# A change to a kernel

A Trainium2 kernel in Tile. Each change is traced through the code before it is run; then its result is given, and at the end why.

## The inputs

From the reference program:

~~~python
D_MODEL = 1024
BATCH = 1
SEQ = 1024
DEPTH = 1
DEC_BATCH = 1
DEC_SEQ = 32
PAST_LEN = 2048
CHUNK = 64
N_META = 16
D_CONV = 512
CONV_WIDTH = 31
N_HEADS = 8
N_KV_HEADS = 2
HEAD_DIM = 64
D_ATTN = N_HEADS * HEAD_DIM
D_KV = N_KV_HEADS * HEAD_DIM
WINDOW = 128
WIN_CHUNKS = WINDOW // CHUNK
N_BUCKETS = 32
MAX_DISTANCE = 256
D_FF = 2816
FFN_CONV_WIDTH = 3
D_IN = 2 * D_CONV + D_ATTN + 2 * D_KV
EPS = 1e-6
NEG_INF = -1e30
kernel_name = 'hymba_conformer_swa_sink_stream_step'
_drawn_inputs = setup_inputs
def setup_inputs(seed: int = 0) -> dict:
    key = jax.random.key(seed)
    ks = jax.random.split(key, 24)
    def nrm(k, shape, s):
        return jax.random.normal(k, shape, jnp.float32) * s
    win = min(WINDOW, PAST_LEN)
    return {
        'x_prompt': nrm(ks[0], (BATCH, SEQ, D_MODEL), 1.0),
        'x_sample': nrm(ks[1], (DEC_BATCH, DEC_SEQ, D_MODEL), 1.0),
        'cache_k_meta': nrm(ks[2], (DEPTH, DEC_BATCH, N_META, N_KV_HEADS, HEAD_DIM), 1.0),
        'cache_v_meta': nrm(ks[3], (DEPTH, DEC_BATCH, N_META, N_KV_HEADS, HEAD_DIM), 1.0),
        'cache_k_win': nrm(ks[4], (DEPTH, DEC_BATCH, win, N_KV_HEADS, HEAD_DIM), 1.0),
        'cache_v_win': nrm(ks[5], (DEPTH, DEC_BATCH, win, N_KV_HEADS, HEAD_DIM), 1.0),
        'state_conv_a': nrm(ks[6], (DEPTH, DEC_BATCH, CONV_WIDTH - 1, D_CONV), 0.5),
        'state_conv_ffn': nrm(ks[7], (DEPTH, DEC_BATCH, FFN_CONV_WIDTH - 1, D_FF), 0.5),
        'meta_tokens': nrm(ks[8], (N_META, D_MODEL), 1.0),
        'rel_bias_table': nrm(ks[9], (N_BUCKETS, N_HEADS), 0.5),
        'norm_mix': 1.0 + nrm(ks[10], (DEPTH, D_MODEL), 0.05),
        'w_in': nrm(ks[11], (DEPTH, D_MODEL, D_IN), D_MODEL ** -0.5),
        'conv_dw_w': nrm(ks[12], (DEPTH, CONV_WIDTH, D_CONV), CONV_WIDTH ** -0.5),
        'conv_dw_b': nrm(ks[13], (DEPTH, D_CONV), 0.01),
        'conv_ln_g': 1.0 + nrm(ks[14], (DEPTH, D_CONV), 0.05),
        'conv_ln_b': nrm(ks[15], (DEPTH, D_CONV), 0.01),
        'attn_sinks': nrm(ks[16], (DEPTH, N_HEADS), 1.0),
        'w_out': nrm(ks[17], (DEPTH, D_CONV + D_ATTN, D_MODEL), (D_CONV + D_ATTN) ** -0.5),
        'norm_ffn': 1.0 + nrm(ks[18], (DEPTH, D_MODEL), 0.05),
        'w_up': nrm(ks[19], (DEPTH, D_MODEL, 2 * D_FF), D_MODEL ** -0.5),
        'ffn_dw_w': nrm(ks[20], (DEPTH, FFN_CONV_WIDTH, D_FF), FFN_CONV_WIDTH ** -0.5),
        'ffn_dw_b': nrm(ks[21], (DEPTH, D_FF), 0.01),
        'w_down': nrm(ks[22], (DEPTH, D_FF, D_MODEL), D_FF ** -0.5),
        'norm_final': 1.0 + nrm(ks[23], (D_MODEL,), 0.05),
    }
def setup_inputs(seed=0):
    import zlib
    import numpy as np
    out = dict(_drawn_inputs(seed))
    spreads = {}
    factors = {'conv_dw_b': 6.566, 'conv_ln_b': 8.0, 'attn_sinks': 8.0, 'ffn_dw_b': 8.0}
    for name, (base, spread) in spreads.items():
        noise = np.random.default_rng([zlib.crc32(name.encode()), seed]).standard_normal(out[name].shape)
        drawn = base * np.exp(spread * noise) if base else spread * noise
        out[name] = jnp.asarray(drawn.astype(out[name].dtype))
    for name, factor in factors.items():
        out[name] = (out[name] * factor).astype(out[name].dtype)
    return out
~~~

## The kernel

This version passes the check below. Parts that the changes do not touch are left out, as marked.

~~~python
import math
from contextlib import nullcontext
import numpy as np
import concourse.bacc as bacc
import concourse.bass as bass
import concourse.tile as tile
from concourse import mybir
from concourse.bass_utils import run_bass_kernel_spmd
F32 = mybir.dt.float32
F32R = mybir.dt.float32r
AF = mybir.ActivationFunctionType
ALU = mybir.AluOpType
PSUM = bass.MemoryType.PSUM
DRAM = bass.MemoryType.DRAM
P = 128
D = 1024
KD = D // P
NMETA = 16
SEQ = 1024
NPR = NMETA + SEQ
NS = 32
T = NPR + NS
CHUNK = 64
# ... lines 24 to 27 left out
DFF = 2816
NF = DFF // P
GF = 2
NG = NF // GF
FW = 3
# ... lines 33 to 38 left out
H0 = NMETA - 4
OB = ((H0, 336 - H0), (336, 384), (720, 352))
# ... lines 41 to 44 left out
AW = (336 - H0, 384, ACCW - 720)
# ... lines 46 to 79 left out
AH = (1, 2, 1, 3, 5, 4, 5)
AG = (('00', '02'), ('h',), ('l',), ('10',), ('12',))
AT = (1, 8)
AT2 = 13
AFE = (0, 3, 18, 19)
GXW = FW - 1 + NPR + FW - 1 + NS
GOW = GXW - (FW - 1)
GS = NPR + FW - 1
MW = NMETA + 1
SEG = 3 * CHUNK
SCW = SEG + MW
KW = SEQ + MW * (-(-SEQ // SEG))
NPRE = 10
# ... lines 93 to 98 stand in the diff
SQB = ((1, 7), (2, 7), (2, 7))
SQD = ((0, 7), (2, 7), (2, 7))
RM = ((27, 31, 41), (45, 48, 53), (56, 59, 63))
VR = 16
BW = SEG + 2 * NMETA
SSW = 128 + NS + NMETA + 1
def _offsets(sizes):
    out, at = {}, 0
    for name, n in sizes:
        out[name] = (at, n)
        at += n
    return out, at
# ... lines 111 to 117 stand in the diff
        return nc.dram_tensor(name, shape, F32, kind="ExternalOutput").ap()
    xT = din("xT", P, KD, T)
    win = din("win", 14, P, KD, P)
    woa = din("woa", 8, P, 4, P)
    woc = din("woc", 8, P, 4, P)
    wup = din("wup", NF, 2, P, KD, P)
    wdn = din("wdn", KD, P, NF, P)
    prm = din("prm", P, NPRM)
    cst = din("cst", P, 4, P)
    oh = din("oh", NB, LINE)
    tab = din("tab", NB, 8)
    snk = din("snk", 8)
    g3r = din("g3r", D)
# ... lines 131 to 134 left out
    yT = dout("yT", P, KD, T - NMETA)
# ... lines 136 to 144 left out
    cfo = dout("cfo", P, NF, 4)
    with tile.TileContext(nc, schedule_with_timeline_sim=True) as tc:
        with tc.tile_pool(name="cons", bufs=1) as cp, tc.tile_pool(name="wp", bufs=2) as wp, \
                tc.tile_pool(name="xp", bufs=1) as xp, tc.tile_pool(name="dr", bufs=1, space=DRAM) as dp:
            body(nc, tc, cp, wp, xp, dp, locals())
    return nc
def body(nc, tc, cp, wp, xp, dp, io):
# ... lines 152 to 155 left out
    def pool(name, side):
        cm = tc.tile_pool(name=name, bufs=1, side=side, reuse_waits="tile")
# ... lines 158 to 160 left out
    def new(pl, name, *shape, dt=F32):
        return pl.tile([P, *shape], dt, tag=name, name=name)
# ... lines 163 to 166 left out
    stout = cp.tile([P, NF, 4], F32, tag="stout", name="stout")
    def pcol(name, i):
        o, _ = PRM[name]
# ... lines 170 to 177 left out
    rbt = new(xp, "rb", T)
# ... lines 179 to 181 left out
    for z, name, b in ((HI, "hi", 0), (HI, "hi", 2), (LO, "lo", 2), (HI, "hi", 1), (LO, "lo", 1), (LO, "lo", 0)):
        z[b] = new(ph, f"{name}{b}", KD, TB[b][1], dt=F32R)
    cC, pc = pool("acc", "left")
    acc = new(pc, "acc", NCV, ACCW)
    cG, pg = pool("glu", "left")
    glu = new(pg, "glu", NCV, EXTW)
    def flat(v):
        return v.rearrange("p a b -> p (a b)")
    def wload(src, dma_lo=False, dst=None):
        raw = wp.tile([P, 1024], F32, tag="raw", name="raw")
        nc.sync.dma_start(raw, src)
        hi, lo = dst or (wp.tile([P, 1024], F32R, tag="whi", name="whi"),
                         wp.tile([P, 1024], F32R, tag="wlo", name="wlo"))
        nc.scalar.copy(hi, raw)
        if dma_lo:
            nc.scalar.activation(lo, raw, AF.Copy, scale=-1.0)
            nc.gpsimd.dma_start(lo, raw, accum_op=ALU.add)
        else:
            nc.vector.tensor_tensor(out=lo, in0=raw, in1=hi.bitcast(F32), op=ALU.subtract)
        return hi, lo
    def wraw(src):
        raw = wp.tile([P, 1024], F32, tag="raw", name="raw")
        nc.sync.dma_start(raw, src)
        return raw
    def wsplit(raw, dst=None, dve=False):
        hi, lo = dst or (wp.tile([P, 1024], F32R, tag="whi", name="whi"),
                         wp.tile([P, 1024], F32R, tag="wlo", name="wlo"))
        nc.scalar.copy(hi, raw)
        if dve:
            nc.vector.tensor_tensor(out=lo, in0=raw, in1=hi.bitcast(F32), op=ALU.subtract)
        else:
            nc.scalar.activation(lo, raw, AF.Copy, scale=-1.0)
            nc.gpsimd.dma_start(lo, raw, accum_op=ALU.add)
        return hi, lo
    def split(hi, lo, src):
        nc.scalar.copy(hi, src)
        nc.vector.tensor_tensor(out=lo, in0=src, in1=hi.bitcast(F32), op=ALU.subtract)
    def mm3(ps, ks, whi, wlo, xhi, xlo, first=True, last=True):
# ... lines 220 to 224 left out
    def rms_steps(sums, c, div, R, root=False):
        parts = sums if isinstance(sums, list) else [sums]
        n = parts[0].shape[-1]
        subs = list(range(0, n - P, P)) + [n - P]
        ns = len(subs)
        fold = root and ns < 3
        ss = R[:, 400:400 + ns]
        v, t, r = (stat[:, c + ns * i:c + ns * i + ns] for i in range(3))
        if root:
            r = rootr[:, :ns]
        for i, at in enumerate(subs):
            for j, z in enumerate(parts):
                nc.tensor.matmul(ss[:, i:i + 1], z[:, at:at + P], ones[:, 0:1], start=j == 0, stop=j == len(parts) - 1)
        if root:
            nc.scalar.activation(r, ss, AF.Sqrt, scale=1.0 / div, bias=eps)
        nc.vector.tensor_scalar(out=v, in0=ss, scalar1=1.0 / div, scalar2=EPS, op0=ALU.mult, op1=ALU.add)
        if root:
            nc.vector.reciprocal(r, r)
        else:
            nc.gpsimd.tensor_tensor(out=r, in0=v, in1=mhalf[:, :ns], op=ALU.pow)
        nc.vector.scalar_tensor_tensor(out=t, in0=r, scalar=-0.5, in1=r, op0=ALU.mult, op1=ALU.mult)
        nc.vector.tensor_tensor(out=t, in0=t, in1=v, op=ALU.mult)
        if not fold:
            nc.vector.scalar_tensor_tensor(out=r, in0=t, scalar=1.5, in1=r, op0=ALU.add, op1=ALU.mult)
# ... lines 249 to 256 left out
        for i, at in enumerate(subs):
# ... lines 258 to 266 left out
        nc.scalar.activation(hi, x, AF.Copy, scale=g)
        nc.vector.scalar_tensor_tensor(out=lo, in0=x, scalar=g, in1=hi.bitcast(F32), op0=ALU.mult, op1=ALU.subtract)
    diag = [cp.tile([P, P], F32, tag=f"diag{i}", name=f"diag{i}") for i in range(4)]
    cPS = tc.tile_pool(name="psA", bufs=1, space=PSUM, reuse_waits="tile")
    pa = cPS.__enter__()
    spots = []
    def mmt():
        if spots:
            return pa.tile([P, 512], F32, tag=spots[-1], name=spots.pop())
        return pa.tile([P, 512], F32, tag="mm", name="mm", bufs=3)
# ... lines 277 to 283 left out
    for b, (t0, n) in enumerate(TB):
        if b == 0:
            pre = [[wp.tile([P, 1024], F32 if t == "raw" else F32R, tag=t, name=t) for t in ("raw", "whi", "wlo")]
                   for c in range(2)]
        for k in range(0, KD, 2):
            if b == 0 and k % 4 == 0:
                for c in range(2):
                    raw, hi, lo = (z[:, k * P:k * P + 512] for z in pre[c])
# ... lines 292 to 294 left out
        if b == 0:
            pre = [z[1:] for z in pre]
# ... lines 297 to 306 left out
        for _ in range(2):
# ... lines 308 to 363 left out
    def chain_taps(n):
        for _ in range(n):
# ... lines 366 to 369 left out
            at = T - (a1 - a0)
# ... lines 371 to 385 left out
        with tc.high_priority(offset=-1000000):
# ... lines 387 to 400 left out
    def bias_setup():
# ... lines 402 to 408 left out
        line = pa.tile([P, 512], F32, tag="s2", name="line", bufs=2)
# ... lines 410 to 416 left out
        t2 = acc[:, 2, 0:4 * BW]
# ... lines 418 to 422 left out
        t3 = acc[:, 3, :]
# ... lines 424 to 457 left out
        for i in range(3):
            at = i * CHUNK + NMETA
# ... lines 460 to 483 left out
    slot = [0]
# ... lines 485 to 487 left out
        ps = mmt()[:, :n]
# ... lines 489 to 498 left out
    def in_evac(c, b, ps):
# ... lines 500 to 530 left out
        else:
# ... lines 532 to 538 left out
            at = 0
            if b == 0:
                qput(qm[:, q, H0:], H0, NMETA)
                at = NMETA
# ... lines 543 to 564 left out
        while pend and pend[0][1] in ready:
# ... lines 566 to 572 left out
        for ps in in_mm(b, w, lead(c, b)):
# ... lines 574 to 587 left out
    def v_rows():
# ... lines 589 to 592 left out
        for dst, off, cs in ((va, 0, [[0]] + [range(i, min(i + 4, NCH)) for i in range(1, NCH, 4)]),
                             (vb, 128, [[1]] + [range(i, min(i + 4, NCH)) for i in range(2, NCH, 4)])):
            for cc in cs:
                vt = pa.tile([P, 512], F32, tag="s2", name="vt", bufs=2)
                for i, c in enumerate(cc):
                    at, n = window(c)
# ... lines 599 to 608 left out
        for ps in zip(*(in_mm(b, pre[c]) for c, b in step)):
# ... lines 610 to 618 left out
    raws = []
# ... lines 620 to 622 left out
    def take(dst=None, dve=False):
# ... lines 624 to 641 left out
    for _ in bias_steps:
        pass
    for _ in vr:
# ... lines 645 to 651 left out
    for f in (SEQ - 128, SEQ - 64):
        at = f + MW * (f // SEG + 1)
# ... lines 654 to 826 left out
    def after_glu():
# ... lines 828 to 835 left out
        for step in AG:
            for op in step:
                if op == "h":
                    raw = raws.pop(0)
                    hi, lo = (wp.tile([P, 1024], F32R, tag=t, name=t) for t in ("whi", "wlo"))
# ... lines 841 to 855 left out
    def ah_mm(m2, i, b):
        hi, lo = woav[m2][i]
        ps = mmt()[:, :OB[b][1]]
# ... lines 859 to 883 left out
    for _ in range(PF):
# ... lines 885 to 902 left out
        for _ in range(min(FILL[i], left)):
# ... lines 904 to 921 left out
    for _ in later:
        pass
    for _ in ahs:
# ... lines 925 to 927 left out
    def ln(b):
# ... lines 929 to 943 left out
        for p in range(1, NCV):
            nc.vector.tensor_tensor(out=zs[0], in0=zs[0], in1=zs[p], op=ALU.add)
        yield LNW[2]
        rms = rms_steps(zs[0], 27 + (b % 2) * 9, DCONV, mu)
        next(rms)
        squared.append(b)
        yield LNW[3]
        next(rms)
        yield LNW[4]
        R = next(rms)
        for p in range(NCV):
            nc.vector.tensor_tensor(out=a[p], in0=a[p], in1=R, op=ALU.mult)
        yield LNW[5]
        for p in range(NCV):
            nc.scalar.activation(a[p], a[p], AF.Silu, scale=pcol("lg", p), bias=pcol("lb", p))
        yield LNW[6]
        while not CVH:
            yield 1
        for p in range(NCV):
            with tc.high_priority(offset=-1000000) if b else nullcontext():
                for lo_, hi_, o in pieces(b, 0, SOFF, OB):
                    split(CVH[b][:, p, lo_:hi_], CVL[b][:, p, lo_:hi_], acc[:, p, o:o + hi_ - lo_])
# ... lines 966 to 969 left out
    ticks, begun, due = [0], [], []
    def tick():
        ticks[0] += 1
        for b, g in enumerate(lns):
            if len(due) == b:
                if ticks[0] < LN0 or begun and ticks[0] < begun[-1] + LNS or any(t[0] <= b for t in tapq):
                    return
                begun.append(ticks[0])
                due.append(ticks[0])
            if ticks[0] >= due[b]:
                due[b] = ticks[0] + next(g, 1000)
    whl, wres, squared, CVH, CVL = {}, [], [], [], []
    def open_cv():
# ... lines 983 to 985 left out
        for b, (t0, n) in enumerate(OB):
            CVH.append(new(pd, f"cvh{b}", 4, n, dt=F32R))
            CVL.append(new(pd, f"cvl{b}", 4, n, dt=F32R))
        for m in range(2):
            wres.append((new(pd, f"wrh{m}", 1024, dt=F32R), new(pd, f"wrl{m}", 1024, dt=F32R)))
    groups = [(m2, i, b) for m2 in range(2) for b in (1, 2) for i in range(2)]
    groups += [(2, i, b) for i in range(2) for b in range(3)] + [(3, i, b) for b in range(3) for i in range(2)]
    for g, (m2, i, b) in enumerate(groups):
        if m2 not in woav:
            woav[m2] = halves(woas.pop(0))
        for k, ps in enumerate(ah_mm(m2, i, b)):
# ... lines 997 to 1008 left out
    if not CVH:
        taps(1e9)
        while len(squared) < 3:
# ... lines 1012 to 1018 left out
    BH = new(ph, "bh", KD, T - H0, dt=F32R)
    BL = new(ph, "bl", KD, T - H0, dt=F32R)
    rbg = new(ph, "rbg", GXW)
    nc.gpsimd.memset(rbg[:, GS:GS + 2], 1.0)
    xd = dp.tile([P, KD, T - H0], F32, tag="xd", name="xd")
    yd = dp.tile([NF, P, T], F32, tag="yd", name="yd")
    yq = dp.tile([2, P, 7, 2, 4, DN], F32, tag="yq", name="yq")
    def conv_half(b, rms):
        t0, n = OB[b]
        at = t0 - H0
        for i, m in enumerate(2 * h + j for h in WOC for j in range(2)):
            hi, lo = whl[m // 2][m % 2]
            ps = mmt()[:, :n]
            for k in range(4):
                mm3(ps, [k], lambda k: hi[:, k, :], lambda k: lo[:, k, :], lambda k: CVH[b][:, k, :],
                    lambda k: CVL[b][:, k, :], k == 0, k == 3)
                tick()
            nc.vector.tensor_tensor(out=X[b][:, m, :], in0=X[b][:, m, :], in1=ps, op=ALU.add)
            sq_sum(X[b][:, m, :], rb[b][:, :n], acc[:, i % 4, t0:t0 + n], i, nc.gpsimd)
            gsplit(BH[:, m, at:at + n], BL[:, m, at:at + n], X[b][:, m, :], pcol("g2", m))
            if i % 2:
                nc.sync.dma_start(xd[:, m - 1:m + 1, at:at + n], X[b][:, m - 1:m + 1, :])
            if rms and i in RS:
                next(rms)
        for _ in rms or ():
            pass
    def rms2(b, pl, tag):
        R = pl.tile([P, 512], F32, tag=tag, name="R", bufs=2)
        rms = rms_steps(rb[b][:, :OB[b][1]], (b % 2) * 9, D, R)
        for _ in range(2):
            next(rms)
            yield
        z = next(rms)
        for lo_, hi_, o in pieces(b, FW - 1, GS, OB):
            nc.scalar.copy(rbg[:, o:o + hi_ - lo_], z[:, lo_:hi_])
        yield
    for b in range(3):
        for _ in lns[b]:
# ... lines 1057 to 1059 left out
    close(cG)
    close(cC)
    cT, pt_ = pool("t", "left")
    THI = [new(pt_, f"th{p}", 3, 4, n, dt=F32R) for p, n in enumerate(PNS)]
    TLO = [new(pt_, f"tl{p}", 3, 4, n, dt=F32R) for p, n in enumerate(PNS)]
    gx0 = new(pt_, "gx0", GXW)
    cR, pr = pool("tr", "left")
    traw = [new(pr, f"traw{i}", 3 * PNS[0]) for i in range(3)]
    hraw = [new(pr, f"hraw{i}", PNS[0]) for i in range(2)]
    t4s = [rbt[:, 0:4 * PNS[0]], new(pr, "t4", 4 * PNS[1])]
    close(cPS)
    with tc.tile_pool(name="psB", bufs=1, space=PSUM, reuse_waits="tile") as pf:
        def mmt():
# ... lines 1073 to 1079 stand in the diff
        free = []
        def hilo(hi, lo, raw):
            nc.scalar.copy(hi, raw)
            nc.vector.tensor_tensor(out=lo, in0=raw, in1=hi.bitcast(F32), op=ALU.subtract)
        def kv(z):
            return z.rearrange("p (a b) -> p a b", b=P)
        def up_src(f, u):
            return d.wup[f, u].rearrange("p a b -> p (a b)")
        def up_srcs(f):
            return up_src(f, 0), up_src(f, 1)
        class Up:
            pass
        ups = {}
# ... lines 1093 to 1122 stand in the diff
                      6: (kv(h12)[:, 4:8], kv(l12)[:, 4:8]), 7: (kv(h34)[:, 0:4], kv(l34)[:, 0:4]),
                      3: (kv(h34)[:, 4:8], kv(l34)[:, 4:8])}
            yield
        def form(q, p, n, e=0):
            a = PAT[p] - H0 + (q in (3, 4)) * PNS[p]
            if q < 5:
                k = 4 * (q in (2, 3))
                return BH[:, k:k + 4, a - e:a + n], BL[:, k:k + 4, a - e:a + n]
            return THI[p][:, q - 5, :, :n], TLO[p][:, q - 5, :, :n]
        def product(ps, q, p, key, n, first, e):
            hi, lo = ups[key].prod[q]
            xh, xl = form(q, p, n, e)
            for j in range(4):
                for w, x, i in ((hi, xh, 0), (hi, xl, 1), (lo, xh, 2)):
                    nc.tensor.matmul(ps, w[:, j, :], x[:, j, :], start=first and j + i == 0, stop=j == 3 and i == 2,
                                     skip_group_check=True)
        def x_cols(k, a, n):
            out = []
            for b, (t0, w) in enumerate(OB):
                lo_, hi_ = max(a, t0), min(a + n, t0 + w)
                if lo_ < hi_:
                    out.append((lo_ - a, hi_ - a, X[b][:, k, lo_ - t0:hi_ - t0]))
            return out
        def t_stage(p):
            n = PNS[p]
            t4 = t4s[p][:, 0:4 * n].rearrange("p (a b) -> p a b", a=4)
            def less(out, k, a, z):
                for lo_, hi_, x in x_cols(k, a, n):
                    nc.vector.scalar_tensor_tensor(out=out[:, lo_:hi_], in0=x, scalar=pcol("g2", k), in1=z[:, lo_:hi_],
                                                   op0=ALU.mult, op1=ALU.subtract)
            late = None
            for j in range(4):
                h, tr = hraw[j % 2][:, :n], traw[j % 3][:, 0:3 * n].rearrange("p (a b) -> p a b", a=3)
                hi, lo = THI[p][:, :, j, :], TLO[p][:, :, j, :]
                for lo_, hi_, x in x_cols(j, PAT[p], n):
                    nc.scalar.activation(h[:, lo_:hi_], x, AF.Copy, scale=pcol("g2", j))
                less(tr[:, 0], j, PAT[p] + n, h)
                less(tr[:, 1], 4 + j, PAT[p] + n, tr[:, 0])
                nc.vector.tensor_tensor(out=tr[:, 2], in0=tr[:, 1], in1=h, op=ALU.subtract)
                less(t4[:, j], 4 + j, PAT[p], tr[:, 1])
                nc.scalar.copy(hi, tr)
                if late:
                    nc.vector.tensor_tensor(out=late[1], in0=late[2], in1=late[0].bitcast(F32), op=ALU.subtract)
                late = hi, lo, tr
                if j == 3:
                    nc.vector.tensor_tensor(out=lo, in0=tr, in1=hi.bitcast(F32), op=ALU.subtract)
                yield
        def t4_stage(p):
            n = PNS[p]
            b = PAT[p] - H0 + n
            hilo(BH[:, 0:4, b:b + n], BL[:, 0:4, b:b + n], t4s[p][:, 0:4 * n].rearrange("p (a b) -> p a b", a=4))
# ... lines 1174 to 1181 left out
        def gate_done(f):
            G, Tm, _ = rows_of(f)
            nc.vector.tensor_tensor(out=G[:, NMETA:], in0=G[:, NMETA:], in1=rbg[:, NMETA:], op=ALU.mult)
            nc.gpsimd.tensor_copy(stout[:, f, 0:2], G[:, NPR:NPR + 2])
            nc.gpsimd.tensor_copy(stout[:, f, 2:4], G[:, GXW - 2:GXW])
            nc.vector.tensor_scalar(out=Tm[:, NMETA:], in0=G[:, NMETA:GOW], scalar1=pcol("fw", f * FW),
                                    scalar2=pcol("fb", f), op0=ALU.mult, op1=ALU.add)
            for k in range(1, FW):
                nc.vector.scalar_tensor_tensor(out=Tm[:, NMETA:], in0=G[:, NMETA + k:k + GOW],
                                               scalar=pcol("fw", f * FW + k), in1=Tm[:, NMETA:],
                                               op0=ALU.mult, op1=ALU.add)
            nc.scalar.activation(Tm[:, NMETA:], Tm[:, NMETA:], AF.Silu)
            nc.vector.tensor_tensor(out=Tm[:, NMETA:], in0=Tm[:, NMETA:], in1=rbg[:, NMETA + FW - 1:], op=ALU.mult)
        def y_done(f):
            G, Tm, Y = rows_of(f)
            tt_ = nc.vector.tensor_tensor
            tt_(out=Y[:, NMETA:NPR], in0=Y[:, NMETA:NPR], in1=Tm[:, NMETA:NPR], op=ALU.mult)
            gated[0] = tt_(out=Y[:, NPR:T], in0=Y[:, NPR:T], in1=Tm[:, GS:GOW], op=ALU.mult).ins
            if not 2 <= f < 18:
                nc.sync.dma_start(yd[f][:, NMETA:T], Y[:, NMETA:T])
                return
            c, i = divmod((f - 2) // 2, 4)
            def halves_of(z):
                z = z[:, NMETA:T].rearrange("p (a b c) -> p b a c", b=2, c=DN)
                return z[:, 0], z[:, 1]
            def put(q, z):
                nc.sync.dma_start(yq[c, :, q - 1, :, i, :], z)
            def form_row(z, at=0):
                return z[:, at:at + 2 * DN].rearrange("p (a c) -> p a c", c=DN)
            if f % 2 == 0:
                b11, b12 = halves_of(Y)
                t1 = form_row(Tm)
                tt_(out=t1, in0=b12, in1=b11, op=ALU.subtract)
                put(1, b11)
                put(5, t1)
                return
            _, Te, Ye = rows_of(f - 1)
            b12, t1 = halves_of(Ye)[1], form_row(Te)
            b21, b22 = halves_of(Y)
            t2, t4, t3 = form_row(G), form_row(G, 2 * DN), form_row(Tm)
            tt_(out=t3, in0=b22, in1=b12, op=ALU.subtract)
            tt_(out=t2, in0=b22, in1=t1, op=ALU.subtract)
            tt_(out=t4, in0=b21, in1=t2, op=ALU.subtract)
            for q, z in ((6, t2), (2, b21), (7, t3), (3, b22), (4, t4)):
                put(q, z)
        SEQ_, SEQL = (1, 5, 6, 2, 7, 3, 4), (1, 6, 7, 5, 3, 2, 4)
        FIRST = (1, 5, 2)
        BANK = {1: 0, 6: 0, 7: 0, 4: 0, 5: 1, 3: 1, 2: 2}
        OUT = {1: (0, 0), 2: (0, 0), 5: (1, 1), 6: (0, 1), 7: (1, 1), 3: (0, 1), 4: (1, 0)}
        def up_dst(f):
            G, _, Y = rows_of(f)
            def dst(row, blk, p):
                n = PNS[p]
                a = PAT[p] + blk * n
                if row:
                    return [(0, n, Y[:, a:a + n])]
                e = 0 if blk else HALO[p]
                return [(lo_, hi_, G[:, o:o + hi_ - lo_]) for lo_, hi_, o in g_pieces(a - e, n + e)]
            return dst
# ... lines 1241 to 1249 stand in the diff
                    banks[k] = mmt()[:, :ns[p] + e]
                ps = banks[k][:, banks[k].shape[-1] - ns[p] - e:]
                product(ps, q, p, key, ns[p], q in FIRST, e)
                copy = fresh and (OUT[q], p) not in begun
                begun.add((OUT[q], p))
                for lo_, hi_, z in dst(*OUT[q], p):
                    if copy:
                        nc.scalar.copy(z, ps[:, lo_:hi_])
# ... lines 1258 to 1266 stand in the diff
            y_done(f)
        region = tc.manual_schedule(engines={mybir.EngineType.PE})
        region.__enter__()
        last_rms = rms2(2, pf, "nm")
        def group(f, u, p, c, mid=None):
            e = 0 if u or c else HALO[p]
            n = PNS[p] + e
            a = PAT[p] + c * PNS[p] - e
            ps = mmt()[:, :n]
            hi, lo = ups[f, u]
            for k in range(KD):
                if mid and k == KD // 2:
                    mid()
                mm3(ps, [k], lambda k: hi[:, k, :], lambda k: lo[:, k, :], lambda k: BH[:, k, a - H0:a - H0 + n],
                    lambda k: BL[:, k, a - H0:a - H0 + n], k == 0, k == KD - 1)
            G, _, Y = rows_of(f)
            if u:
                nc.scalar.copy(Y[:, a:a + n], ps)
            else:
                for lo_, hi_, o in g_pieces(a, n):
                    nc.scalar.copy(G[:, o:o + hi_ - lo_], ps[:, lo_:hi_])
# ... lines 1288 to 1292 left out
        def rms_step():
            with tc.high_priority():
                next(last_rms)
        for i in range(4):
# ... lines 1297 to 1299 left out
            next(t0s)
        w_plain(1, 0, *plain[:2])
        for i in range(4):
            group(0, 1, i // 2, i % 2)
            if i == 0:
                with tc.high_priority():
                    next(last_rms)
                gate_done(0)
            if i == 1:
                next(t1s)
        w_plain(1, 1, *plain[2:])
        next(t1s)
        y_done(0)
        gate_start(1)
        for i, (u, p, c) in enumerate(((0, 1, 0), (0, 1, 1), (0, 0, 0), (1, 1, 0), (1, 1, 1), (0, 0, 1), (1, 0, 0), (1, 0, 1))):
            group(1, u, p, c)
            if i in (0, 2):
                next(t1s)
            if i == 4:
                t4_stage(1)
                close(cR)
# ... lines 1321 to 1326 stand in the diff
                next(forms)
            if i > 4:
                next(forms)
            if i == 5:
                gate_done(1)
        t4_stage(0)
        for _ in forms:
            pass
        y_done(1)
        ny = T - NMETA
        def row(q, p):
            a = (q - 5) * 4 * PNS[p]
            return [flat(z[p].rearrange("p a b c -> p (a b) c"))[:, a:a + ny] for z in (THI, TLO)]
        arow = row(7, 0), row(7, 1)
        crow = row(5, 0), row(5, 1), row(6, 0), row(6, 1)
        late = [rbt[:, 0:ny], gx0[:, 0:ny], rbg[:, 0:ny]]
        class Feed:
# ... lines 1344 to 1346 left out
            def fill(self):
                while self.jobs and self.stages:
                    dst, src, view = self.jobs.pop(0)
                    z = self.stages.pop(0)
                    raw = view(z)
                    nc.sync.dma_start(raw, src)
                    self.ready.append((dst, raw, z))
            def take(self, keep=True):
                dst, raw, z = self.ready.pop(0)
                hilo(*dst, raw)
# ... lines 1357 to 1359 left out
        def f_job(c, q, p):
            return (form(q, p, DN), yq[c, :, q - 1, p], lambda z: z[:, 0:4 * DN].rearrange("p (a b) -> p a b", b=DN))
        def y_job(dst, f, a=0, n=T - NMETA):
            return [z[:, a:a + n] for z in dst], yd[f][:, NMETA + a:NMETA + a + n], lambda z: z[:, 0:n]
        def w_job(dst, i, k, f0, f1):
            return (dst, d.wdn[i * k:i * k + k, :, f0:f1, :].rearrange("m p a b -> p m (a b)"),
# ... lines 1366 to 1370 left out
        def fraw():
            return wp.tile([P, 1024], F32, tag="raw", name="raw")
        def d_mm(ps, w, rows, t0, n):
            at = t0 - NMETA
            mm3(ps, range(len(rows)), lambda k: w[0][:, k * P:k * P + P], lambda k: w[1][:, k * P:k * P + P],
                lambda k: rows[k][0][:, at:at + n], lambda k: rows[k][1][:, at:at + n])
        pairs = [(q, p) for q in SEQ_ for p in range(2)]
        def dn_forms(c, mp):
            src = [d.wdn[2 * mp + i, :, 8 * c + 2:8 * c + 10, :].rearrange("p a b -> p (a b)") for i in range(2)]
            g, u = fraw(), fraw()
            return w_forms(("d", c, mp), src, (g, u[:, 0:512], u[:, 512:]))
        def run(gen, forms, hook=None, at=(1, 3, 5, 7, 9, 11, 13)):
            for i, (q, p) in enumerate(gen):
                for _ in range(at.count(i) if forms else 0):
                    next(forms, None)
                if hook:
                    hook(q, p)
# ... lines 1388 to 1395 stand in the diff
        feeda = Feed([y_job(arow[0], 0), w_job(wa[1], 1, 4, 0, 2), y_job(arow[1], 1, 0, ny // 2),
                      y_job(arow[1], 1, ny // 2, ny // 2)], [x1a, x1b, x1c, x2c])
        feed = Feed([f_job(0, q, p) for q in (1, 6, 5, 2, 4) for p in range(2)], [])
        first = []
        def first_hook(q, p):
            if q == 7:
                if p == 0:
                    feeda.take(keep=False)
                    feeda.jobs.append(w_job(wa[0], 0, 4, 0, 2))
                    feeda.stages.append(x1a)
                    feeda.ready.append(feeda.ready.pop(0))
                    feeda.fill()
                else:
                    feeda.take(keep=False)
                    feeda.take(keep=False)
            if q == 5 and p:
                first.append(dn_forms(*STEPS[0]))
                next(first[0])
            if q == 3:
                if p:
                    feeda.take(keep=False)
                    feed.stages += [x1b, x2b, rbt]
                    feed.fill()
            if q == 2 and p:
                feeda.take(keep=False)
                feed.stages += [x1a, x2a]
                feed.fill()
        run(up_strassen(NF - 1, [(q, p) for q in SEQL for p in range(2)]), None, first_hook)
        TAKES = {0: 2, 1: 1, 3: 1, 4: 1, 12: 1, 15: 1, 17: 1, 19: 1, 21: 1}
        for i, (m, b) in enumerate([(m, b) for m in range(KD - 1, -1, -1) for b in (1, 2)] +
                                   [(m, 0) for m in range(KD - 1, -1, -1)]):
            for _ in range(TAKES.get(i, 0)):
                with tc.issue_after(copied if i > 9 else summed[0]) if i > 9 or i == 0 else nullcontext():
                    feed.take(keep=i >= 9)
                if i == 3:
                    feed.stages += late
                    feed.fill()
            t0, n = YB[b]
            ps = mmt()[:, :n]
            d_mm(ps, [z[:, m % 4] for z in wa[m // 4]], arow, t0, n)
            copied = nc.scalar.copy(X[b][:, m, t0 - OB[b][0]:], ps).ins
            if i % 2 and i > 5:
                with tc.issue_after(gated[0]):
                    next(first[0], None)
        feed = Feed([f_job(0, q, p) for q in (7, 3) for p in range(2)], late)
        for _ in range(4):
            feed.take()
        def xd_add(mp):
            for b, (t0, n) in enumerate(YB):
                z = nc.gpsimd.dma_start(X[b][:, 2 * mp:2 * mp + 2, t0 - OB[b][0]:],
                                        xd[:, 2 * mp:2 * mp + 2, t0 - H0:t0 - H0 + n], accum_op=ALU.add)
            return z.ins
        wend = []
        def wend_job(i):
            hi, lo = (free.pop(0).rearrange("p (a b) -> p a b", a=2) for _ in range(2))
            wend.append((hi, lo))
            return w_job((hi, lo), i, 2, 18, 22)
# ... lines 1453 to 1459 left out
        for i, (c, mp) in enumerate(STEPS):
            hook = None
            if i == 3:
                feed = Feed([f_job(1, q, p) for q, p in pairs], late)
                hook = lambda q, p: feed.take()
            elif i == 7:
                feed = Feed([y_job(crow[k], 18 + k) for k in range(4)], late)
                wfeed = Feed([], [fraw(), fraw()])
                hook = last_hook
            run(strassen(("d", c, mp), pairs, dn_dst(mp), (DN, DN), fresh=False),
                dn_forms(*STEPS[i + 1]) if i < 7 else None, hook)
# ... lines 1471 to 1477 left out
        def final(pos, parts):
            t0, n = ENDS[pos]
            rms = rms_steps(parts, (pos % 2) * 12, D, pf.tile([P, 512], F32, tag="nm", name="R", bufs=2), True)
            for _ in range(2):
                next(rms)
                yield
            R = next(rms)
            yield
            w = 2
            for k in range(KD):
                for lo_, hi_, x in x_cols(k, t0, n):
                    nc.vector.scalar_tensor_tensor(out=x, in0=x, scalar=pcol("g3", k), in1=R[:, lo_:hi_],
                                                   op0=ALU.mult, op1=ALU.mult)
                if (k + 1) % w == 0:
                    for lo_, hi_, x in x_cols(slice(k + 1 - w, k + 1), t0, n):
                        nc.sync.dma_start(d.yT[:, k + 1 - w:k + 1, t0 - NMETA + lo_:t0 - NMETA + hi_], x)
# ... lines 1494 to 1499 left out
        def turned(i, m):
            nc.scalar.copy(xts[i][:, (m - 3) * P:(m + 1) * P], tbank[0])
        def turn(i, m, out=True):
            if m % 4 == 0:
                tbank[0] = mmt()
            at = NMETA + i * P - H0
            nc.tensor.transpose(tbank[0][:, m % 4 * P:m % 4 * P + P], X[0][:, m, at:at + P], ident)
# ... lines 1507 to 1511 left out
        for pos, (t0, n) in enumerate(ENDS):
            scrs = [z[:, i:i + n] for z in (rbg, gx0)[:2 - pos] for i in range(0, GXW - n + 1, n)]
            last = pos + 1 == len(ENDS)
            for m in range(KD):
                ps = mmt()[:, :n]
                d_mm(ps, [z[:, m % 2] for z in wend[m // 2]], crow, t0, n)
                if pos and FS <= m < FS + 3:
                    next(fin, None)
# ... lines 1520 to 1522 left out
                for lo_, hi_, x in x_cols(m, t0, n):
                    nc.vector.tensor_tensor(out=x, in0=x, in1=ps[:, lo_:hi_], op=ALU.add)
                    nc.scalar.activation(to[:, lo_:hi_], x, AF.Square)
                if 0 < m < KD - last:
                    nc.gpsimd.tensor_tensor(out=parts[0], in0=parts[0], in1=to, op=ALU.add)
                elif m:
# ... lines 1529 to 1531 left out
                if pos and m >= FS + 3:
                    next(fin, None)
            for _ in fin or ():
                pass
            fin = final(pos, parts)
        def settle(t):
            yt, ts = yts[t], stat[:, 27 + 9 * t:36 + 9 * t]
            v, r, w, u = ts[:, 6:7], ts[:, 7:8], ts[:, 8:9], ts[:, 4:5]
            nc.scalar.activation(r, ts[:, 3:4], AF.Sqrt, scale=1.0 / D, bias=ts[:, 5:6])
            nc.vector.scalar_tensor_tensor(out=v, in0=ts[:, 3:4], scalar=1.0 / D, in1=ts[:, 5:6], op0=ALU.mult,
                                           op1=ALU.add)
# ... lines 1543 to 1545 left out
            nc.vector.tensor_scalar(out=u, in0=w, scalar1=r, scalar2=1.5, op0=ALU.mult, op1=ALU.add)
            if t + 1 < NTOK:
                nc.vector.tensor_tensor(out=r, in0=r, in1=u, op=ALU.mult)
                yield
                nc.scalar.activation(yt, yt, AF.Copy, scale=r)
                nc.sync.dma_start(d.yk[t], yt)
            else:
                nc.scalar.activation(yt[:, SPL:], yt[:, SPL:], AF.Copy, scale=r)
# ... lines 1554 to 1560 left out
        for t in range(NTOK):
            at = t * P
            xt, yt, ts = xts[t], yts[t], stat[:, 27 + 9 * t:36 + 9 * t]
            for i in range(4):
                ps = mmt()[:, :2 * P].rearrange("p (a b) -> p a b", a=2)
                for k in range(4):
                    xh, xl = (z[:, at:at + P] for z in crow[k])
# ... lines 1568 to 1598 left out
        for _ in done:
            pass
        for _ in fin:
# ... lines 1602 to 1682 left out
~~~

## The check

Each version is built for the chip and then run in the instruction-level simulator with its race detector on. The run must end, and the outputs must be finite and agree with the reference within bounds. A version can fail by a data race, a semaphore race, a deadlock, NaN or inf, wrong values, a read of memory that it has not written, or a refusal by the build. The simulator fills memory that was never written with NaN and refuses most reads of bytes that still belong to an earlier tile. Tile gives a tile its slot at its first write; tiles of one tag take their slots in the order in which the code first writes them, while other ready work may be reordered; a deadlock over slots is found when the kernel is built.

## Change 1, to the kernel above

~~~diff
--- before.py
+++ after.py
@@ -93,6 +93,12 @@
 PNS = (264, 264)
 PAT = (NMETA, NMETA + 2 * 264)
 HALO = (NMETA - H0, 0)
+L2F, L2E = 4, 20
+L2N = PNS[0] + HALO[0]
+XAT = {2: ((1, 0), (2, 0), (2, 1), (4, 0)), 3: ((1, 0), (1, 1), (2, 1))}
+L2SEQ = (1, 5, 6, 2, 3, 7, 4)
+L2AT = {"even": (1, 3, 5, 8, 10, 14, 16), "odd": (1, 3, 4, 5, 6, 7, 8, 9, 10, 11), "in": (1, 3, 5, 8, 9, 10, 11, 12, 12, 13),
+        "out": (1, 3, 5, 6, 7, 9, 10)}
 DN = 264
 FORD = (0, 1, *range(2, 10, 2), *range(3, 10, 2), *range(10, 18, 2), *range(11, 18, 2), 18, 19, 20, 21)
 NSUM = 1
@@ -111,7 +117,7 @@
 PRM, NPRM = _offsets([("g1", KD), ("g2", KD), ("g3", KD), ("cw", NCV * CW), ("cb", NCV), ("lg", NCV),
                       ("lb", NCV), ("fw", NF * FW), ("fb", NF), ("fst", NF * (FW - 1))])
 def build():
-    nc = bacc.Bacc("TRN2", target_bir_lowering=False, num_devices=1)
+    nc = bacc.Bacc("TRN2", target_bir_lowering=False, num_devices=1, dynamic_dma_scratch_size=4096)
     def din(name, *shape):
         return nc.dram_tensor(name, shape, F32, kind="ExternalInput").ap()
     def dout(name, *shape):
@@ -1073,7 +1079,7 @@
             return pf.tile([P, 512], F32, tag="mm", name="mm", bufs=6)
         xf = [flat(x) for x in X]
         rows0, rows1 = (gx0, xf[0][:, 0:GOW], xf[0][:, GOW:GOW + T]), (xf[2][:, 0:GXW], xf[2][:, GXW:GXW + GOW], rbt)
-        raws = xf[1][:, 1056:2080], xf[2][:, 2150:2662], xf[1][:, 2112:2624]
+        raws = xf[1][:, 1072:2096], xf[2][:, 2150:2662], xf[1][:, 2112:2624]
         fst = prm[:, PRM["fst"][0]:PRM["fst"][0] + NF * 2].rearrange("p (a b) -> p a b", a=NF)
         def rows_of(f):
             return rows1 if f > 1 and f % 2 == 0 else rows0
@@ -1093,30 +1099,70 @@
         def w_plain(f, u, hi, lo):
             hilo(hi, lo, wraw(up_src(f, u)))
             ups[f, u] = kv(hi), kv(lo)
+        def w_part(hi, lo, raw):
+            nc.scalar.copy(hi, raw)
+            nc.scalar.activation(lo, raw, AF.Copy, scale=-1.0)
+            nc.gpsimd.dma_start(lo, raw, accum_op=ALU.add)
+        l2q, l2r, l2s = (xf[1][:, i:i + n] for i, n in ((0, 512), (512, 512), (2624, 256)))
+        l2w = []
+        def w_level2(g):
+            while len(l2w) < 3:
+                l2w.append(free.pop(0))
+            tt_ = nc.vector.tensor_tensor
+            z = l2w[2]
+            hilo(z[:, 0:512], z[:, 512:1024], g)
+            tt_(out=l2q[:, 0:256], in0=g[:, 0:256], in1=l2r[:, 0:256], op=ALU.subtract)
+            tt_(out=l2r[:, 0:256], in0=l2r[:, 0:256], in1=l2r[:, 256:512], op=ALU.add)
+            tt_(out=l2q[:, 256:512], in0=l2r[:, 0:256], in1=g[:, 0:256], op=ALU.subtract)
+            tt_(out=l2s, in0=g[:, 256:512], in1=l2q[:, 256:512], op=ALU.subtract)
         def w_forms(key, src, raws):
             w = ups[key] = Up()
             g, a, b = raws
             A, B = slice(0, 512), slice(512, 1024)
             for z, y in ((b, src[1][:, B]), (a, src[1][:, A]), (g, src[0])):
                 nc.sync.dma_start(z, y)
+            if isinstance(key, int) and key % 2 == 0 and L2F <= key < L2E:
+                nc.sync.dma_start(l2r, up_src(key + 1, 0)[:, B])
             yield
-            a22, hg, lg, h12, l12, h34, l34 = (free.pop(0) for _ in range(7))
+            two = isinstance(key, int) and L2F <= key < L2E
+            if key == L2E:
+                free[:] = l2w + free[2:4] + [free[1], free[0]] + free[4:]
+            a22, hg, lg, h12, l12, h34, l34 = (None if two and i == 2 else free.pop(0) for i in range(7))
             tt_ = nc.vector.tensor_tensor
             hilo(a22[:, A], a22[:, B], b)
             tt_(out=b, in0=a, in1=b, op=ALU.add)
             tt_(out=a, in0=g[:, A], in1=a, op=ALU.subtract)
             yield
-            hilo(hg, lg, g)
+            if two:
+                w_part(hg[:, A], hg[:, B], g[:, A])
+            else:
+                hilo(hg, lg, g)
             yield
+            if two and key % 2 == 0:
+                w_level2(g[:, B])
+                yield
             hilo(h12[:, A], l12[:, A], b)
             tt_(out=b, in0=b, in1=g[:, A], op=ALU.subtract)
             yield
             hilo(h12[:, B], l12[:, B], b)
             tt_(out=g[:, B], in0=g[:, B], in1=b, op=ALU.subtract)
             yield
+            if two and key % 2 == 0:
+                w_part(l2w[0][:, A], l2w[0][:, B], l2r)
+                yield
+                w_part(l2w[1][:, A], l2w[1][:, B], l2q)
+                yield
             hilo(h34[:, A], l34[:, A], a)
             yield
             hilo(h34[:, B], l34[:, B], g[:, B])
+            if two:
+                free.extend((hg, h12, l12, h34, l34, a22))
+                k, h = kv(hg), kv(a22)
+                h12, l12, h34, l34 = (kv(z) for z in (h12, l12, h34, l34))
+                w.prod = {1: (k[:, 0:4], k[:, 4:8]), 4: (h[:, 0:4], h[:, 4:8]), 5: (h12[:, 0:4], l12[:, 0:4]),
+                          6: (h12[:, 4:8], l12[:, 4:8]), 7: (h34[:, 0:4], l34[:, 0:4]), 3: (h34[:, 4:8], l34[:, 4:8])}
+                yield
+                return
             free.extend((h34, l34, hg, lg, a22) if key == NF - 1 else (h12, l12, hg, lg, h34, l34, a22))
             w.prod = {1: (kv(hg)[:, 0:4], kv(lg)[:, 0:4]), 2: (kv(hg)[:, 4:8], kv(lg)[:, 4:8]),
                       4: (kv(a22)[:, 0:4], kv(a22)[:, 4:8]), 5: (kv(h12)[:, 0:4], kv(l12)[:, 0:4]),
@@ -1241,9 +1287,13 @@
         def dn_dst(mp):
             return lambda row, blk, p: x_cols(2 * mp + row, NMETA + (2 * p + blk) * DN, DN)
         summed, gated = [None], [None]
-        def strassen(key, steps, dst, ns, halo=(0, 0), fresh=True):
-            banks, begun = {}, set()
+        def strassen(key, steps, dst, ns, halo=(0, 0), fresh=True, pre=(), inner=None):
+            banks, begun = {}, set(pre)
             for q, p in steps:
+                if q == "L":
+                    next(inner)
+                    yield q, p
+                    continue
                 k = p, BANK[q]
                 e = halo[p] if q in (1, 2) else 0
                 if q in FIRST:
@@ -1258,9 +1308,75 @@
                     else:
                         summed[0] = nc.vector.tensor_tensor(out=z, in0=z, in1=ps[:, lo_:hi_], op=ALU.add).ins
                 yield q, p
+        def l2_blocks(Z, k):
+            return Z[:, k:8:2, 0:2 * 2 * PNS[0]].rearrange("p k (b n) -> p k b n", n=2 * PNS[0])[:, :, :, 0:L2N]
+        def x_level2():
+            w = L2N
+            st = xf[1][:, 0:4 * w].rearrange("p (k b n) -> p k b n", k=2, b=2)
+            b11, b12, b21, b22 = st[:, 0, 0], st[:, 0, 1], st[:, 1, 0], st[:, 1, 1]
+            tt_ = nc.vector.tensor_tensor
+            e = HALO[0]
+            for r in range(2):
+                nc.sync.dma_start(st, l2_blocks(BH, 4 + r).bitcast(F32))
+                nc.gpsimd.dma_start(st, l2_blocks(BL, 4 + r).bitcast(F32), accum_op=ALU.add)
+                yield
+                h = b12[:, 0:e]
+                tt_(out=h, in0=h, in1=b22[:, 0:e], op=ALU.add)
+                tt_(out=h, in0=h, in1=b21[:, 0:e], op=ALU.subtract)
+                tt_(out=h, in0=h, in1=b11[:, 0:e], op=ALU.add)
+                tt_(out=b12, in0=b12, in1=b11, op=ALU.subtract)
+                tt_(out=b22, in0=b22, in1=b12, op=ALU.subtract)
+                tt_(out=b11, in0=b22, in1=b11, op=ALU.subtract)
+                w_part(XH[:, 0:2, r, :], XL[:, 0:2, r, :], st[:, 0])
+                w_part(XH[:, 2, r, :], XL[:, 2, r, :], b22)
+                yield
+                tt_(out=l2t[r], in0=b21, in1=b22, op=ALU.subtract)
+                yield
+            a = PAT[1] - H0
+            for r in range(2):
+                hilo(BH[:, 4 + r, a:a + PNS[1]], BL[:, 4 + r, a:a + PNS[1]], l2t[r][:, e:])
+            yield
+        l2t = xf[1][:, 2624:2624 + L2N], xf[0][:, GOW + T:GOW + T + L2N]
+        def level2(f):
+            a22, s32, a12 = (kv(z) for z in l2w)
+            w = {1: (a12[:, 0:2], a12[:, 4:6]), 2: (a12[:, 2:4], a12[:, 6:8]), 3: (a12[:, 0:2], a12[:, 4:6]),
+                 4: (a22[:, 2:4], a22[:, 6:8]), 5: (a22[:, 0:2], a22[:, 4:6]), 6: (s32[:, 2:4], s32[:, 6:8]),
+                 7: (s32[:, 0:2], s32[:, 4:6])}
+            at = 0, PAT[1] - H0 - HALO[0]
+            def xs(q):
+                if q < 5:
+                    k, a = 4 + 2 * (q in (2, 3)), at[q > 2]
+                    return [z[:, k:k + 2, a:a + L2N] for z in (BH, BL)]
+                return [z[:, {7: 0, 5: 1, 6: 2}[q]] for z in (XH, XL)]
+            banks = {}
+            dsts = up_dst(f), up_dst(f + 1)
+            for q in L2SEQ:
+                if q == 6:
+                    hilo(l2w[2][:, 0:256], l2w[2][:, 512:768], l2s)
+                if q == 2:
+                    banks[2] = pf.tile([P, 512], F32, tag="nm", name="R", bufs=2)
+                elif q in FIRST:
+                    banks[BANK[q]] = mmt()
+                ps = banks[BANK[q]][:, 0:L2N]
+                hi, lo = w[q]
+                xh, xl = xs(q)
+                for j in range(2):
+                    for z, x, i in ((hi, xh, 0), (hi, xl, 1), (lo, xh, 2)):
+                        nc.tensor.matmul(ps, z[:, j, :], x[:, j, :], start=q in FIRST and j + i == 0,
+                                         stop=j == 1 and i == 2, skip_group_check=True)
+                row, p = OUT[q]
+                ps = ps[:, L2N - PNS[p] - HALO[p]:]
+                for lo_, hi_, z in dsts[row](0, 0, p):
+                    if q in (4, 5):
+                        nc.scalar.copy(z, ps[:, lo_:hi_])
+                    else:
+                        nc.vector.tensor_tensor(out=z, in0=z, in1=ps[:, lo_:hi_], op=ALU.add)
+                yield
         def up_strassen(f, steps):
             gate_start(f)
-            for q, p in strassen(f, steps, up_dst(f), PNS, HALO):
+            two = L2F <= f < L2E
+            pre = [((0, 0), p) for p in range(2)] if two and f % 2 else ()
+            for q, p in strassen(f, steps, up_dst(f), PNS, HALO, True, pre, level2(f) if two and not f % 2 else None):
                 if (q, p) == (3 if f < NF - 1 else 2, 1):
                     gate_done(f)
                 yield q, p
@@ -1321,6 +1437,7 @@
                 cR, pr = pool("sl", "left")
                 sl = new(pr, "sl", 4 * (T - NMETA), dt=F32R)
                 sl = [sl[:, i * 1024:i * 1024 + 1024] for i in range(4)]
+                XH, XL = (new(pr, z, 3, 2, L2N, dt=F32R) for z in ("xh", "xl"))
                 rawr = [wp.tile([P, 1024], F32R, tag="raw", name="rawr") for _ in range(2)]
                 free += sl[:3] + rawr + sl[3:] + plain
                 forms = w_forms(2, up_srcs(2), raws)
@@ -1388,8 +1505,26 @@
             for _ in forms or ():
                 pass
         STEPS = [(c, mp) for c in range(2) for mp in (3, 2, 1, 0)]
+        even = [z for z in pairs if z[0] != 2]
+        for i in (4, 6, 8, 10, 12, 14, 16):
+            even.insert(i, ("L", 0))
+        even[14:18] = even[16], even[14], even[15], even[17]
+        odd = [z for z in pairs if z[0] != 2]
+        forms2 = x_level2()
         for f in range(2, NF - 1):
-            run(up_strassen(f, pairs), w_forms(f + 1, up_srcs(f + 1), raws))
+            kind = "even" if f % 2 == 0 else "odd"
+            steps = even if f % 2 == 0 else odd
+            hook = None
+            if not L2F <= f < L2E:
+                steps = pairs
+            if f < L2F:
+                hook = lambda q, p: next(forms2, None) if (q, p) in XAT[f] else None
+            at = (1, 3, 5, 7, 9, 11, 13)
+            if f + 1 == L2F:
+                at = L2AT["in"]
+            elif L2F <= f < L2E:
+                at = L2AT["out" if f + 1 == L2E else kind]
+            run(up_strassen(f, steps), w_forms(f + 1, up_srcs(f + 1), raws), hook, at)
         wa = [form(3, p, 2 * P) for p in range(2)]
         x1a, x1b, x1c, x2a, x2b, x2c = (z[:, i:i + n] for z, i, n in (
             (xf[1], 0, ny), (xf[1], ny, ny), (xf[1], 2 * ny, ny // 2), (xf[2], 0, ny), (xf[2], ny, ny), (xf[2], 2150, ny // 2)))
~~~

### Trace

1. The hunks in diff order.
- Constants: `L2N` = 264+4 = 268, `XAT`, `L2SEQ`, `L2AT`.
- `dynamic_dma_scratch_size=4096` on `Bacc`.
- `raws[0]` moves to `xf[1][:,1072:2096]`.
- `w_part`; `l2q`/`l2r`/`l2s` at `xf[1]` 0:512, 512:1024, 2624:2880; `l2w`; `w_level2`.
- `w_forms`: an `l2r` load, six or seven pops of `free`, extra stages.
- `strassen`: "L" steps and `pre`.
- `l2_blocks`, `x_level2` (`st` = `xf[1][:,0:1072]`, `XH`, `XL`, `l2t`, in-place `BH`/`BL`), `level2` (PSUM tags "mm" and "nm").
- `up_strassen` passes `pre` and `inner`.
- `XH`/`XL` join pool "sl".
- The driving loop gets `even`, `odd`, hooks and `at`.

2. Space. `XH` and `XL` add 2·3·2·268·4 = 12864 bytes per partition; the scratch setting goes down to 4096, and the Trainium skill puts the usual descriptor scratch at 16 KiB, so 12288 bytes may come back. Growth is about 576 bytes. The full total cannot be formed from the printed lines. No refusal is shown.

3. Columns of X. `X[0]` has 8·324 = 2592 columns, `X[1]` 3072, `X[2]` 2816. `l2t[1]` sits at GOW+T = 1074+1072 = 2146 to 2414: inside `xf[0]`, past the Y row. `l2t[0]` is 2624:2892, clear of `raws[2]` (2112:2624). `st` ends at 1072, where `raws[0]` begins. Overlaps by design: `st` with `l2q` and `l2r`, `l2t[0]` with `l2s`. Their order needs a trace (step 7).

4. Algebra of level 2. Weights: S1 = A21+A22 in `l2r[0:256]`, S2 and S3 in `l2q`, S4 = A12−S2 in `l2s`. `w[5]` is S1, `w[6]` S2, `w[7]` S3, `w[4]` A22. `w[3]` is read from `l2w[2]` after the `hilo` at `q == 6`, which follows product 1, so A11 is already consumed. X side: `b12` becomes T1, `b22` T2, `b11` T3, `XH` holds T3, T1, T2, and the map `{7: 0, 5: 1, 6: 2}` agrees. `l2t` = B21−T2 is T4. On the four halo columns the adjusted `b12` makes T2 = b21−b12 and T4 = b12, so 528:532 of `BH` may stay unwritten. Banks: (0,1) receives P1+P6 plus P5+P3; (1,1) P5 plus P1+P6+P7; (1,0) P1+P6+P7+P4. These close.

5. PSUM slots. An even step has banks 0 and 1 for two values of p, four "mm" tiles, plus two for level 2: six, equal to `bufs=6`. Product 2 uses "nm" with two. All these matmuls are on PE in written order, and each bank is used by one group. No slot cycle appears.

6. Weight buffers. `free` holds 10; the key-4 forms pop 6 and `l2w` takes 3, leaving 1; six return, 7. Each later key pops 6 of 7, the old `hg` becoming the new `hg`, and so on. Odd f: `hg` rewritten at index 4 (product 1 done at 1), `h12` halves at 6 and 7 (5 done at 3, 6 at 5), `h34` at 10 and 11 (7 done at 7, 3 at 9). Even f, with L at 4, 6, 8, 10, 12, 14, 15: `h12` at 8 and 10 (5 at 3, 6 at 7), `h34` at 14 and 16 (7 at 11, (3,1) at 16 itself, traced first). At key 20 the reordered list gives ten tiles. `gate_done` at (3,1), index 16, follows the last L at 15. This is sound.

7. Does anything overwrite `st` before `x_level2` is finished with it? Seven nexts are needed: per r, DMA, compute, `l2t`, then the final `hilo`. f=2 hooks at (1,0), (2,0), (2,1), (4,0) give nexts 1 to 4, the fourth loading `st` for r=1. f=3 hooks: (1,0) is next 5 (T1, T2, T3 and `XH`), (1,1) is next 6: `tt_(out=l2t[r], in0=b21, in1=b22, op=ALU.subtract)`. For f=3, `at = L2AT["in"]` begins with 1, and index 1 in `pairs` is (1,1). In `run` the line `next(forms, None)` stands before `hook(q, p)`. So at index 1 the key-4 forms first advance, and since 4 is even and in range, `nc.sync.dma_start(l2r, up_src(key + 1, 0)[:, B])` is traced, writing `xf[1][512:1024]`. Only then does next 6 read `b21` = columns 536:804 and `b22` = 804:1072.

8. Consequence. Tile orders accesses as traced, so the subtraction waits for the DMA and reads weights of feature tile 5 in all 268 columns of `b21` and the first 220 of `b22`. No race: the order is determined. `l2t[1]` is finite but is not T4 for r=1. At next 7 it goes through `hilo` into `BH[:,5,532:796]` and `BL`. `level2` product 4 reads it for j=1 (`at[1]` = 528, k = 4), feeding row 1, G of the odd tiles 5 to 19, columns of block p=0. Everything was written before being read, so no NaN arises.

9. Are the in-place rows used again as plain X? `BH[:,4:6,532:796]` holds T4 after next 7 at (2,1) of f=3, traced after product (2,1) of that f, so f=3 is safe. For f = 20 the loop sets `steps = pairs`, and f = 21 runs `SEQL`; both include (2,1). `form(2, 1, 264)` gives k=4, a=532: `BH[:,4:8,532:796]`. Product 2 needs B21 there, yet rows 4 and 5 hold T4 and no printed line restores them. G of tiles 20 and 21 is then wrong over 264 columns, also finite. It is a second, independent source of wrong numbers, leaving step 7 unneeded for the verdict.

10. Remaining places. `w_part` uses ScalarE for SBUF copies and a GpSimd DMA for the accumulate and cast; the Trainium skill says accumulate and cast during DMA go through GpSimd, so these are legal. The accumulate into `st` follows the plain load by a tracked dependency. The level-2 adds read one PSUM operand on VectorE.

11. Weighing. Steps 7 to 9 are certain on every schedule: large finite errors reach G for several odd tiles and for tiles 20 and 21, go through the gate into `w_down` and the output columns, and are far above rounding. No earlier build refusal, race or slot cycle was found; the space total stays a small doubt. The forecast is finite, wrong values.

Verdict before the run: it gives wrong values (chance of passing: 4 in 100).

### Result

The version deadlocked.

~~~text
DeadlockException: Deadlock detected!
Tile raw_8789 (needed by I-8793, InstDMACopy from kernel.py::1123) is waiting for a slot of tag 'raw' (without tag= or offset=, a tile's tag is its name) of pool 'wp' (bufs=2); all of that tag's slots are held by raw_8790, rawr_4148.
If the tiles on a line above must be live at the same time, raise bufs= for their tag or give some of them another tag.
  line 1806, in kernel: r = run_bass_kernel_spmd(build(), [ins], core_ids=[0]).results[0]
  line 152, in build: with tile.TileContext(nc, schedule_with_timeline_sim=True) as tc:
~~~

## Trying a fix

Line 1123 is the load in `w_forms`. In `dn_forms`, `u` (raw_8790) is loaded first, `g` (raw_8789) last; the second slot is still rawr_4148. At `key == NF - 1` only `h12` and `l12` leave `free`, so both `rawr` tiles must hold those roles. They stand at places 3 and 4 before key 4, but `None if two and i == 2` skips a pop, making them `l12` and `h34`. At key 20 the reordered list leaves the second as spare; key 21 makes it `a22` and returns it. A repair must move the tile at place 2 at key `L2F`, ahead of the last: `l2w[2]` is written at index 8, where only a spare is safe (`l34` still serves product 7). Steps 7 and 9 hold too; the same patch starts key 4's loads after next 6 and rebuilds B21 from `xd`.

~~~diff
--- before.py
+++ after.py
@@ -98,5 +98,5 @@
 XAT = {2: ((1, 0), (2, 0), (2, 1), (4, 0)), 3: ((1, 0), (1, 1), (2, 1))}
 L2SEQ = (1, 5, 6, 2, 3, 7, 4)
-L2AT = {"even": (1, 3, 5, 8, 10, 14, 16), "odd": (1, 3, 4, 5, 6, 7, 8, 9, 10, 11), "in": (1, 3, 5, 8, 9, 10, 11, 12, 12, 13),
+L2AT = {"even": (1, 3, 5, 8, 10, 14, 16), "odd": (1, 3, 4, 5, 6, 7, 8, 9, 10, 11), "in": (2, 3, 5, 8, 9, 10, 11, 12, 12, 13),
         "out": (1, 3, 5, 6, 7, 9, 10)}
 DN = 264
@@ -1126,4 +1126,6 @@
             yield
             two = isinstance(key, int) and L2F <= key < L2E
+            if key == L2F:
+                free.insert(8, free.pop(2))
             if key == L2E:
                 free[:] = l2w + free[2:4] + [free[1], free[0]] + free[4:]
@@ -1513,4 +1515,10 @@
         forms2 = x_level2()
         for f in range(2, NF - 1):
+            if f + 1 == L2E:
+                o21 = PAT[1] - H0
+                x21 = xf[1][:, 0:2 * PNS[1]].rearrange("p (k n) -> p k n", k=2)
+                nc.sync.dma_start(x21, xd[:, 4:6, o21:o21 + PNS[1]])
+                for k in range(2):
+                    gsplit(BH[:, 4 + k, o21:o21 + PNS[1]], BL[:, 4 + k, o21:o21 + PNS[1]], x21[:, k], pcol("g2", 4 + k))
             kind = "even" if f % 2 == 0 else "odd"
             steps = even if f % 2 == 0 else odd
~~~

With the move, `h12` and `l12` are the two `rawr` tiles at every key through 21, so both slots return for `g` and `u`. Key 4 writes no tile before f=3's last product from it is traced. T4 is read from intact `st`, and f=20 and 21 find B21 restored before use, with no added tile. The smaller descriptor scratch, the space total and left-out lines such as `gate_start` remain the risks; a pass is more likely than not. Chance of passing: 77 in 100.

The patched version was refused by the build.

~~~text
ValueError: Unable to balance aps with more than 3 dims for APs x1_2298 and bh_3135 with shapes [128, 4, 1, 268] and [128, 2, 2, 268]; aps [[3072, 128], [268, 4], [1, 1], [1, 268]] and [[8480, 128], [2120, 2], [528, 2], [1, 268]]
  Generated at kernel.py:1322
  line 1814, in kernel: r = run_bass_kernel_spmd(build(), [ins], core_ids=[0]).results[0]
  line 152, in build: with tile.TileContext(nc, schedule_with_timeline_sim=True) as tc:
~~~

### A second try, on top of the first

The slot deadlock is gone; a refusal that it hid now shows. Line 1322 is the plain load of `st` in `x_level2`. Its destination x1 (`xf[1]`) is contiguous over both leading free dims, hence 4 blocks of 268. The source, rows 4+r and 6+r of `BH`, steps 2120 elements, twice the row of T-H0 = 1060, and inside each row 528 to the second block. No single step covers those four blocks, so with the partitions and the 268 elements the source needs four dims, and the message allows three. The accumulating load from `BL` on the next line has the same shape. A repair must issue both per row pair: partitions, two blocks, 268 elements. The `XL` accumulates and the `xd` load already have at most three dims.

~~~diff
--- before.py
+++ after.py
@@ -1320,6 +1320,7 @@
             e = HALO[0]
             for r in range(2):
-                nc.sync.dma_start(st, l2_blocks(BH, 4 + r).bitcast(F32))
-                nc.gpsimd.dma_start(st, l2_blocks(BL, 4 + r).bitcast(F32), accum_op=ALU.add)
+                for j in range(2):
+                    nc.sync.dma_start(st[:, j], l2_blocks(BH, 4 + r)[:, j].bitcast(F32))
+                    nc.gpsimd.dma_start(st[:, j], l2_blocks(BL, 4 + r)[:, j].bitcast(F32), accum_op=ALU.add)
                 yield
                 h = b12[:, 0:e]
~~~

Each transfer now moves one row of blocks with three dims on either side, and the two rows land in disjoint halves of `st`, so the same bytes arrive. Each accumulate follows its own plain load through Tile's dependency. The new risk is the one extra GpSimd accumulate per r against the smaller descriptor scratch; older doubts are the space total and left-out lines. No other printed transfer has four dims, so a pass is likely. Chance of passing: 80 in 100.

The patched version passed the check.

The pass confirms that both `raw` slots open in time and that the split transfers build; on a chip it was not run. The patch cures the fault. It keeps level 2 and gives up one index of overlap for key 4's loads, and two transfers per r become four. No run tested the `L2AT` and `xd` hunks alone. "only a spare is safe" at index 8 is false: key 3's `hg` and `lg` are done by index 7. "A repair must move the tile" is too: other orders of `free` serve. So is "A repair must issue both per row pair": one transfer per block column also has three dims on either side.

## Why change 1 failed

A tag with `bufs=2` whose slots are both held serves a new tile only after an old one's last use; the message names the two tiles that hold them. Before the change, seven pops per key left places 3 and 4 as `h12` and `l12`, and the `NF - 1` branch retired exactly those. The second fault's rule also comes from its message: both sides of a DMA must balance within three dims. The whole-block loads into `st`, new in the change, broke it.

On a chip. The build stops while the instructions are being ordered, so no program exists and nothing reaches a chip.

The trace in hindsight. Step 6 went wrong: "At key 20 the reordered list gives ten tiles … This is sound." It counted tiles and tested rewrite indices, but took the tiles as interchangeable. Carrying the names given by `tag="raw", name="rawr"` through keys 4, 5, 20 and 21 would have shown one of them as `a22`. The step also left out the indices of "in". There `l2w[2]` is the tile that key 3 uses as `l34`, and `w_level2` writes it at index 8, before (7,1) and both products 3 of f = 3 are traced. Those products would have read weights of key 4, so this was a further source of wrong values. The move of the tile at place 2 removes it, since `l2w[2]` is then a spare.

Step 10 judged the transfers by engine and order, and did not count the dims of `l2_blocks`; hence the refusal that came second was missed too.

Steps 7 and 9 recount correctly, but the build stopped first, so their wrong values were never run. The patched version has neither: "in" now starts at 2, after the (1,1) hook, and `gsplit` rebuilds rows 4 and 5 from `xd` before f = 20.

To carry over. When a change reorders a list of reused buffers of which some occupy slots of a tag that is needed again later, follow each buffer by name to the point of release; a matching count does not show that the right ones are let go.
